# A change to a kernel

A Trainium2 kernel in raw Bass for eight cores. Each change is traced through the code before it is run; then its result is given, and at the end why.

## The inputs

From the reference program:

~~~python
D_MODEL = 1024
BATCH = 8
SEQ = 2048
DEPTH = 2
DEC_BATCH = 128
DEC_SEQ = 1
PAST_LEN = 16384
D_MIX = D_MODEL
D_A = 3 * D_MIX // 8
D_C = 3 * D_MIX // 8
D_B = D_MIX - D_A - D_C
POOL_WINDOWS = (2, 4, 8, 16)
N_POOL_GROUPS = len(POOL_WINDOWS)
POOL_GROUP_DIM = D_B // N_POOL_GROUPS
POOL_STATE = max(POOL_WINDOWS) - 1
CONV_A_WIDTH = 31
CONV_C_WIDTH = 3
D_IN = 2 * D_A + D_B + 3 * D_C
D_FF = 4 * D_MODEL
D_PLE = 256
EPS = 1e-6
def setup_inputs(seed: int = 0) -> dict:
    key = jax.random.key(seed)
    ks = jax.random.split(key, 32)
    f32 = jnp.float32
    nrm = lambda k, shape, s: jax.random.normal(k, shape, f32) * s
    return {
        "x_prompt": nrm(ks[0], (BATCH, SEQ, D_MODEL), 1.0),
        "x_sample": nrm(ks[1], (DEC_BATCH, DEC_SEQ, D_MODEL), 1.0),
        "state_conv_a": nrm(ks[2], (DEPTH, DEC_BATCH, CONV_A_WIDTH - 1, D_A), 1.0),
        "state_pool": nrm(ks[3], (DEPTH, DEC_BATCH, POOL_STATE, D_B), 1.0),
        "state_conv_c": nrm(ks[4], (DEPTH, DEC_BATCH, CONV_C_WIDTH - 1, D_C), 1.0),
        "p_prompt": nrm(ks[5], (DEPTH, BATCH, SEQ, D_PLE), 1.0),
        "p_sample": nrm(ks[6], (DEPTH, DEC_BATCH, DEC_SEQ, D_PLE), 1.0),
        "norm_mix_g": 1.0 + nrm(ks[7], (DEPTH, D_MODEL), 0.05),
        "w_in": nrm(ks[8], (DEPTH, D_MODEL, D_IN), D_MODEL ** -0.5),
        "conv_a_w": nrm(ks[9], (DEPTH, CONV_A_WIDTH, D_A), CONV_A_WIDTH ** -0.5),
        "conv_a_b": nrm(ks[10], (DEPTH, D_A), 0.02),
        "ln_a_g": 1.0 + nrm(ks[11], (DEPTH, D_A), 0.05),
        "ln_a_b": nrm(ks[12], (DEPTH, D_A), 0.02),
        "pool_w": nrm(ks[13], (DEPTH, N_POOL_GROUPS, POOL_GROUP_DIM, POOL_GROUP_DIM), POOL_GROUP_DIM ** -0.5),
        "pool_scale": 1.0 + nrm(ks[14], (DEPTH, D_B), 0.1),
        "conv_c_w": nrm(ks[15], (DEPTH, CONV_C_WIDTH, D_C), CONV_C_WIDTH ** -0.5),
        "w_out": nrm(ks[16], (DEPTH, D_MIX, D_MODEL), D_MIX ** -0.5),
        "norm_mlp_g": 1.0 + nrm(ks[17], (DEPTH, D_MODEL), 0.05),
        "w_up": nrm(ks[18], (DEPTH, D_MODEL, D_FF), D_MODEL ** -0.5),
        "w_down": nrm(ks[19], (DEPTH, D_FF, D_MODEL), D_FF ** -0.5),
        "norm_ple_g": 1.0 + nrm(ks[20], (DEPTH, D_MODEL), 0.05),
        "w_ple_gate": nrm(ks[21], (DEPTH, D_MODEL, D_MODEL), D_MODEL ** -0.5),
        "w_ple_proj": nrm(ks[22], (DEPTH, D_PLE, D_MODEL), D_PLE ** -0.5),
        "final_norm_g": 1.0 + nrm(ks[23], (D_MODEL,), 0.05),
    }
~~~

## The kernel

This version passes the check below. Parts that the changes do not touch are left out, as marked.

~~~python
import numpy as np
from contextlib import ExitStack
import concourse.bass as bass
import concourse.mybir as mybir
from concourse.bass_utils import run_bass_kernel_spmd
F32 = mybir.dt.float32
BF16 = mybir.dt.bfloat16
ALU = mybir.AluOpType
AF = mybir.ActivationFunctionType
AX = mybir.AxisListType
NCORES = 8
D = 1024
# ... lines 13 to 20 left out
DEPTH = 2
EPS = 1e-6
WIN = (2, 4, 8, 16)
NSLOT = 8
# ... lines 25 to 29 left out
P_CAB, P_LNG, P_LNB, P_PSC, P_CCW, P_QB, P_QG, P_QH, NPARAM = 56, 62, 68, 74, 78, 96, 144, 192, 240
class Tile:
    def __init__(self, idx, seg, li, s0, ph, ns=0):
        self.idx, self.li, self.s0, self.ph, self.ns = idx, li, s0, ph, ns
        self.lo, self.wp = s0 * 128, ph * 128
        self.w, self.h0 = self.wp + ns, seg * 1024 + s0 * 128
SEG_TILES = [
    [Tile(0, 0, 0, 0, 4), Tile(1, 0, 1, 4, 4)],
    [Tile(2, 1, 0, 0, 3), Tile(3, 1, 1, 3, 3), Tile(4, 1, 2, 6, 2, NS_TOK)],
]
PASSES = [(l, seg) for l in range(DEPTH) for seg in range(2)]
LAST = len(PASSES) - 1
def phase_order(ph, n, tiles, s_tail=0, r_head=0):
# ... lines 43 to 45 left out
    for t in tiles:
        out += [(ph, m, t) for m in (tail[::-1] if t is tiles[-1] else tail)]
    return out
def norm_tiles(n):
    return SEG_TILES[PASSES[n + 1][1]] if n < LAST else SEG_TILES[0]
def pass_steps(n):
    l, seg = PASSES[n]
# ... lines 53 to 59 left out
    if n > 0:
        ups = [i for i, s in enumerate(main) if s[0] == "up"][0]
        main[ups:ups] = [("gate", m, t) for m in (6, 7) for t in SEG_TILES[PASSES[n - 1][1]]]
    after = [[] for _ in range(len(main) + 1)]
# ... lines 64 to 71 left out
    seen = {}
    for i, (ph, m, t) in enumerate(main):
        if ph in norm_of and (ph != "ple" or n == LAST):
# ... lines 75 to 86 left out
            if done and kind == "ple" and n == LAST:
                for c in range(8):
                    at = main.index(("ple", c // 2, tiles[t.li - 1])) if t.li else place
# ... lines 90 to 120 left out
def later_steps(n):
    tiles, past = SEG_TILES[PASSES[n][1]], SEG_TILES[PASSES[n - 1][1]]
# ... lines 123 to 139 left out
    def inc(self, name, *key, by=1):
        self.now[name] = self.now.get(name, 0) + by
        self.made[(name,) + key] = self.now[name]
        return self.sem(name), by
# ... lines 144 to 150 left out
    def wait_ge(self, name, *key):
        v = self.marks.value((name,) + key)
        if self.past.get(name, 0) < v:
            self.eng.wait_ge(self.marks.sem(name), v)
            self.past[name] = v
# ... lines 156 to 165 left out
class Builder:
# ... lines 167 to 176 left out
    def declare(self):
# ... lines 178 to 187 left out
        self.wd = {
            "w_in": di("w_in", [DEPTH, 17, 128, 1024]), "w_out": di("w_out", [DEPTH, 8, 128, 1024]),
# ... lines 190 to 202 left out
    def alloc(self):
        nc, sb = self.nc, self.sb
        self.M = Marks(nc, self.es, self.counted)
# ... lines 206 to 209 left out
        at = {"R": 0}
        def carve(home, shape, dt, lo=None):
# ... lines 212 to 214 left out
            if lo is None:
# ... lines 216 to 227 left out
        self.MIX = carve("R", [8, SEGW], BF16)
# ... lines 229 to 242 left out
        self.STA = carve("R", [3, 48], F32)
        self.STU = carve("R", [2, 32], F32)
        self.STV = carve("R", [3, 18], F32)
        self.SCC = carve("R", [3, NS_TOK, 2], F32)
        self.FQ = [self.N[:, 4 + i // 2, (i % 2) * 512:(i % 2) * 512 + 512] for i in range(8)]
        self.PPL = self.N[:, 0:4, 0:512].rearrange("p i (k c) -> p i k c", k=4)
        self.WS = [sb("WS%d" % i, [128, 8, 128], BF16) for i in range(NSLOT)]
# ... lines 250 to 257 left out
        self.CAWT = sb("CAWT", [128, 3, 31], F32)
        self.YAH = sb("YAH", [128, 3, NS_TOK], F32)
        self.SSS = sb("SSS", [128, 2, NS_TOK], F32)
# ... lines 261 to 269 left out
        self.INVW = sb("INVW", [128, 2], F32)
        self.INVC = sb("INVC", [128, 2, 8, 2], F32)
        self.FIX = sb("FIX", [128, 8, 2], F32)
        self.RS = sb("RS", [128, SEGW], F32)
        self.ACC = self.RS[:, 0:512].rearrange("p (q m) -> p q m", q=4)
# ... lines 275 to 278 left out
        self.YAS = small[:, 0:48].rearrange("p (a b) -> p a b", a=3)
        self.TAS = small[:, 48:96].rearrange("p (a b) -> p a b", a=3)
        self.LNS = small[:, 128:160].rearrange("p (a b) -> p a b", a=2)
        self.SMT = small[:, 160:192].rearrange("p (a b) -> p a b", a=2)
        self.YSS = self.SQ[1][:, 384:432].rearrange("p (a b) -> p a b", a=3)
# ... lines 284 to 288 left out
        self.worder, self.wdone = [], {}
        self.rings()
    def rings(self):
# ... lines 292 to 300 left out
        for n, (l, seg) in enumerate(PASSES):
            for what, kind, m, t in A_STEPS[n]:
                if what == "a":
                    sig(("glu", n, m, t.idx), ("glu", n, m, t.idx))
# ... lines 305 to 323 left out
    def mix_order(self, n):
        seg = PASSES[n][1]
        tiles = SEG_TILES[seg]
        def gates(*ms):
            return [("gate", m, t) for m in ms for t in SEG_TILES[PASSES[n - 1][1]]] if n else []
# ... lines 329 to 338 left out
    def slot(self, i):
        return self.WS[i % NSLOT] if i >= 0 else self.WX[-1 - i]
    def u_rows(self, n):
        return self.UTW[n == 0][0:2]
    def v_rows(self, n, j):
        return self.V0 if n == 0 and j == 0 else self.V
    def window_rows(self, n):
        return self.UTW[n == 0][2:4]
    def col(self, at):
        return self.PRM[:, at:at + 1]
    def gain(self, kind, n, c):
        l = PASSES[n][0]
        if kind == "mlp":
            return self.col(P_GMLP + l * 8 + c)
        if kind == "ple":
            return self.col(P_GPLE + l * 8 + c)
        if kind == "fin" or n == LAST:
            return self.col(P_GFIN + c)
        return self.col(P_GMIX + PASSES[n + 1][0] * 8 + c)
    def root(self, kind, n, t):
        if kind == "mlp" or kind == "fin" and t.li == 0:
            return self.RS[:, t.lo:t.lo + t.w]
        return self.PB[self.bank_of[("ss", kind, n, t.idx)]][:, 0:t.w]
    def pe_program(self):
        nc, M = self.nc, self.M
        pe = Side(M, nc.tensor)
        holder, rest, slots, open_ = [None] * 8, list(range(8)), {}, {}
        def bank(key, freed_by, keep=False):
# ... lines 367 to 369 left out
            if holder[b] is not None:
# ... lines 371 to 374 left out
        def weight(name, n, i):
            key = (name, n, i)
            if name == "w_in" and n == 0 and i >= 8:
                pe.wait_ge("wx%d" % (i - 8))
                return 7 - i
            if key not in slots:
                slots[key] = len(self.worder)
                self.worder.append(key)
                pe.wait_ge("w%d" % (slots[key] % NSLOT), slots[key])
# ... lines 384 to 439 left out
        def a_step(n, what, kind, m, t):
# ... lines 441 to 444 left out
            elif what == "a":
                sg, sv = weight("w_in", n, 3 + m), weight("w_in", n, m)
                ag = ("ag", n, m, t.idx), ("sg", n, m, t.idx), sg
                av = ("av", n, m, t.idx), ("glu", n, m, t.idx), sv
                if n == 0 and m == 0 and t is SEG_TILES[0][1]:
# ... lines 450 to 454 left out
            elif what == "u":
                us = [(("u", n, i, t.idx), ("us", n, i, t.idx), weight("w_in", n, 6 + i)) for i in range(2 if n == 0 else 0)]
                if n > 0:
                    project(("u", n, m, t.idx), ("us", n, m, t.idx), weight("w_in", n, 6 + m), mix_rows(n, t), t.w)
                elif m == 0:
                    side_by_side(us, fresh_rows(t), t.w, range(8), "all")
            elif what == "gate":
                gate(n - 1, m, t, False)
        def conv(n, g):
            pb = bank(("conv", n, g), ("yq", n, g))
            pe.wait_ge("diag", PASSES[n][0], g // 2)
# ... lines 466 to 472 left out
            ins.then_inc(*M.inc("mm", "conv", n, g))
# ... lines 474 to 494 left out
        def ln_sums_samples(n):
            pb = bank(("ln_ss", n), ("xm_s", n))
            pe.wait_ge("ya_s", n, 2)
            for j in range(3):
                ins = nc.tensor.matmul(pb[:, 0:16], self.ONF[:], self.YAS[:, j, :], start=(j == 0), stop=(j == 2))
            ins.then_inc(*M.inc("mm", "ln_ss", n))
            pb = bank(("ln_qs", n), ("var_s", n))
            pe.wait_ge("ys_s", n, 2)
            for j in range(3):
                ins = nc.tensor.matmul(pb[:, 0:16], self.ONB[:], self.YSS[:, j, :], start=(j == 0), stop=(j == 2))
            ins.then_inc(*M.inc("mm", "ln_qs", n))
        def pool_map(n, tiles):
            for i in range(2):
                for t in tiles:
                    pb = bank(("pool", n, i, t.idx), ("mix_b", n, i, t.idx))
                    pe.wait_ge("pld", n, i)
                    if t.ns:
                        pe.wait_ge("pls", n, i)
                    nc.tensor.matmul(pb[:, 0:t.w], self.PW[:, PASSES[n][0], i, :], self.MIX[:, 3 + i, t.lo:t.lo + t.w],
                                     start=True, stop=True).then_inc(*M.inc("mm", "pool", n, i, t.idx))
        def gates(n, *ms):
            for m in ms if n >= 0 else []:
                for t in SEG_TILES[PASSES[n][1]]:
                    gate(n, m, t, False)
        def mixing(n, seg):
            tiles = SEG_TILES[seg]
            def cc(j, t):
                project(("cc", n, j, t.idx), ("cc", n, j, t.idx), weight("w_in", n, 11 + j), mix_rows(n, t), t.w)
            def cx(j, t):
                project(("cx", n, j, t.idx), ("v", n, j, t.idx), weight("w_in", n, 14 + j), mix_rows(n, t), t.w)
# ... lines 525 to 527 left out
            for g in range(6):
                conv(n, g)
                if g >= 2:
                    ln_sums(n, g - 2)
            for j in range(3):
                for t in tiles:
                    if n > 0 or j > 0:
                        cc(j, t)
                    if j == 0 and t is tiles[0]:
# ... lines 537 to 539 left out
                    if j == 0 and t is tiles[0]:
# ... lines 541 to 548 left out
                for t in tiles:
                    project(("cb", n, j, t.idx), ("mix_c", n, j, t.idx), weight("w_in", n, 8 + j), mix_rows(n, t), t.w)
            gates(n - 1, 2, 3, 4, 5)
        def out_rows(n, t):
            def rows(k):
                if k < 3:
                    pe.wait_ge("mix_a%d" % k, n)
                    if t.ns:
# ... lines 557 to 559 left out
                else:
                    pe.wait_ge("mix_c", n, k - 5, t.idx)
                return self.MIX[:, k, t.lo:t.lo + t.w]
            return rows
        def out(n, m, t):
            tiles = SEG_TILES[PASSES[n][1]]
# ... lines 566 to 569 left out
            elif m == 0 and t in tiles[:2]:
                if t is tiles[0]:
# ... lines 572 to 576 left out
        def up(n, m, t):
# ... lines 578 to 580 left out
            if t is SEG_TILES[PASSES[n][1]][0] and m < UP_HEAD:
# ... lines 582 to 629 left out
        def step(n, what, kind, m, t):
# ... lines 631 to 642 left out
            elif what == "ple":
                gate(n, m, t, t is SEG_TILES[PASSES[n][1]][0])
# ... lines 645 to 647 left out
        for n, (l, seg) in enumerate(PASSES):
# ... lines 649 to 656 left out
    def act_program(self):
        nc, M = self.nc, self.M
# ... lines 659 to 662 left out
        def ring(bufs, of, key):
            i, held = of[key]
            if held is not None:
# ... lines 666 to 687 left out
        def u_copy(n, i, t):
            pb = psum("u", n, i, t.idx)
            ins = nc.scalar.copy(self.u_rows(n)[i][:, t.s0:t.s0 + t.ph, 2:130], pb[:, 0:t.wp].rearrange("p (s m) -> p s m", s=t.ph))
            if t.ns:
                ins = nc.scalar.copy(self.STU[:, i, 16:32], pb[:, t.wp:t.w])
            ins.then_inc(*M.inc("us", n, i, t.idx))
# ... lines 694 to 709 left out
        def silu(n, l, j):
            act.wait_ge("xn", n, j)
            for q in range(j * 8, j * 8 + 8):
                ins = nc.scalar.activation(self.YQ[:, q, :], self.YQ[:, q, :], AF.Identity, bias=self.col(P_QH + l * 24 + q),
                                           scale=self.col(P_QG + l * 24 + q))
# ... lines 715 to 719 left out
        def silu_samples(n, l):
            act.wait_ge("xn_s", n)
            for j in range(3):
                ya = self.YAS[:, j, :]
                nc.scalar.activation(ya, ya, AF.Identity, bias=self.LNH[:, 6 + l * 3 + j:7 + l * 3 + j],
                                     scale=self.LNH[:, l * 3 + j:l * 3 + j + 1]).then_inc(*M.inc("xg_s", n, j))
                act.wait_ge("xg_s", n, j)
                nc.scalar.activation(self.TAS[:, j, :], ya, AF.Tanh).then_inc(*M.inc("th_s", n, j))
# ... lines 728 to 731 left out
        def mixing(n, l, seg):
            for what, j, t in self.mix_order(n):
# ... lines 734 to 750 left out
                elif what == "pool":
                    for i in range(2):
                        for tt in SEG_TILES[seg]:
                            nc.scalar.activation(self.MIX[:, 3 + i, tt.lo:tt.lo + tt.w], psum("pool", n, i, tt.idx)[:, 0:tt.w],
                                                 AF.Copy, scale=self.col(P_PSC + l * 2 + i)).then_inc(*M.inc("mix_b", n, i, tt.idx))
        def step(n, what, kind, m, t):
# ... lines 757 to 764 left out
            elif what == "up":
                if PASSES[n][1] == 1:
# ... lines 767 to 770 left out
            elif what in ("ple", "gate"):
                ple_tanh(n if what == "ple" else n - 1, m, t)
                if what == "ple" and m == 7 and t is SEG_TILES[1][-1]:
# ... lines 774 to 780 left out
        for n, (l, seg) in enumerate(PASSES):
            for what, kind, m, t in A_STEPS[n]:
                if what == "sq":
                    square(kind, n - 1, m, t)
                elif what == "norm":
# ... lines 786 to 788 left out
                    if n == 0 or t is SEG_TILES[PASSES[n - 1][1]][-1]:
                        warm(AF.Tanh)
                elif what == "a":
                    pb = psum("ag", n, m, t.idx)
                    s = ring(self.SIG, self.sig_of, ("glu", n, m, t.idx))
# ... lines 794 to 803 left out
    def dve_program(self):
        nc, M = self.nc, self.M
# ... lines 806 to 810 left out
        def chained(ins):
            count[0] += 1
            ins.then_inc(*M.inc("own", count[0]))
            dve.wait_ge("own", count[0])
        def scaled(kind, n, c, t, out):
            dve.wait_ge("rs", kind, n, t.idx)
            return nc.vector.scalar_tensor_tensor(out, self.H[:, c, t.h0:t.h0 + t.w], self.gain(kind, n, c),
                                                  self.root(kind, n, t), op0=ALU.mult, op1=ALU.mult)
        def normed(kind, n, c, t):
            buf = self.N if kind == "nx" else self.NP
            if kind == "nx":
                dve.wait_ge(*h_label(kind, n, c, t))
            scaled(kind, n, c, t, buf[:, c, t.lo:t.lo + t.w]).then_inc(*M.inc("n", kind, n, c, t.idx))
        def final(kind, n, c, t):
            scaled(kind, n, c, t, self.H[:, c, t.h0:t.h0 + t.w]).then_inc(*M.inc("fo", kind, n, c, t.idx))
        def build_diag(l, j, half=None):
            q, nq = (j * 8, 8) if half is None else (j * 8 + 4 * half, 4)
            ins = nc.vector.tensor_tensor(self.DG[:, q:q + nq, :, :].rearrange("p q d (r c) -> p (q d r) c", c=16),
                                          self.MSK[:].unsqueeze(1).broadcast_to([128, nq * 40, 16]),
                                          self.WT[:, q * 40:(q + nq) * 40].unsqueeze(2).broadcast_to([128, nq * 40, 16]), op=ALU.mult)
            if half != 0:
                ins.then_inc(*M.inc("diag", l, j))
        def past(n, seg):
            if seg == 0:
                ins = nc.vector.memset(self.GQ[:, :, 0:4], 0.0)
            else:
                ins = nc.vector.tensor_copy(self.GQ[:, :, 0:4], self.GC[:])
            ins.then_inc(*M.inc("glu_past", n))
        def glu(n, j, t):
            s = self.SIG[self.sig_of[("glu", n, j, t.idx)][0]]
            dve.wait_ge("sg", n, j, t.idx)
            av = psum("av", n, j, t.idx)
            if PASSES[n][1] == 1:
                nc.vector.scalar_tensor_tensor(
                    self.STA[:, j, t.s0 * 4:(t.s0 + t.ph) * 4].rearrange("p (s m) -> p s m", s=t.ph),
                    s[:, 0:t.wp].rearrange("p (s m) -> p s m", s=t.ph)[:, :, 124:128], 1.0,
                    av[:, 0:t.wp].rearrange("p (s m) -> p s m", s=t.ph)[:, :, 124:128], op0=ALU.add, op1=ALU.mult)
            if t.ns:
                nc.vector.scalar_tensor_tensor(self.STA[:, j, 32:48], s[:, t.wp:t.w], 1.0, av[:, t.wp:t.w],
# ... lines 850 to 865 stand in the diff
                rows = self.HIST[:, j % 2, :, :]
                chained(nc.vector.tensor_tensor(rows, rows, self.CAWT[:, j, 0:30].unsqueeze(1).broadcast_to([128, 16, 30]),
                                                op=ALU.mult))
                ins = nc.vector.tensor_reduce(self.YAH[:, j, :], rows, axis=AX.X, op=ALU.add)
            for i in range(2 if part else 0):
                for h in range(2):
                    ins = nc.vector.tensor_reduce(self.SSS[h * 64:(h + 1) * 64, i, :],
                                                  self.SPL[h * 64:(h + 1) * 64, i, :, 15 - (WIN[2 * i + h] - 1):15],
                                                  axis=AX.X, op=ALU.add)
            ins.then_inc(*M.inc("hist", n, part))
            dve.wait_ge("hist", n, part)
        def conv_out(n, l, g):
            nc.vector.tensor_tensor(self.YQ[:, g * 4:g * 4 + 4, :], psum("conv", n, g)[:].rearrange("p (q m) -> p q m", q=4),
                                    self.PRM[:, P_QB + l * 24 + g * 4:P_QB + l * 24 + g * 4 + 4].unsqueeze(2).broadcast_to([128, 4, 128]),
                                    op=ALU.add).then_inc(*M.inc("yq", n, g))
        def variance(n):
            dve.wait_ge("m2", n)
            nc.vector.scalar_tensor_tensor(self.RSTD, psum("ln_q", n)[:, 0:128], float(D) / DA, self.M2, op0=ALU.mult,
                                           op1=ALU.subtract).then_inc(*M.inc("var", n))
        def centred(n, j):
            y = self.YQ[:, j * 8:j * 8 + 8, :]
            mean = psum("ln_s", n)[:, 0:128]
            nc.vector.tensor_tensor(y, y, mean.unsqueeze(1).broadcast_to([128, 8, 128]), op=ALU.subtract).then_inc(*M.inc("xm", n, j))
        def normalised(n, j):
            y = self.YQ[:, j * 8:j * 8 + 8, :]
            dve.wait_ge("rstd", n)
            dve.wait_ge("xm", n, j)
            nc.vector.tensor_tensor(y, y, self.RSTD.unsqueeze(1).broadcast_to([128, 8, 128]), op=ALU.mult).then_inc(*M.inc("xn", n, j))
        def gated_a(n, j):
            dve.wait_ge("th", n, j)
            nc.vector.scalar_tensor_tensor(self.YM[:, j * 8:j * 8 + 8, :], self.T[:], 1.0, self.YQ[:, j * 8:j * 8 + 8, :],
                                           op0=ALU.add, op1=ALU.mult).then_inc(*M.inc("ym", n, j))
        def samples_centred(n):
            dve.wait_ge("m2_s", n)
            mean = psum("ln_ss", n)[:, 0:16]
            nc.vector.scalar_tensor_tensor(self.LNS[:, 1, :], psum("ln_qs", n)[:, 0:16], float(D) / DA, self.LNS[:, 0, :],
                                           op0=ALU.mult, op1=ALU.subtract).then_inc(*M.inc("var_s", n))
            nc.vector.tensor_tensor(self.YAS[:], self.YAS[:], mean.unsqueeze(1).broadcast_to([128, 3, 16]), op=ALU.subtract
                                    ).then_inc(*M.inc("xm_s", n))
        def samples_norm(n):
            dve.wait_ge("xm_s", n)
            dve.wait_ge("rstd_s", n)
            nc.vector.tensor_tensor(self.YAS[:], self.YAS[:], self.LNS[:, 1, :].unsqueeze(1).broadcast_to([128, 3, 16]), op=ALU.mult
                                    ).then_inc(*M.inc("xn_s", n))
        def samples_gated(n):
            for j in range(3):
# ... lines 912 to 924 stand in the diff
            sums = self.window_rows(n)[1]
            out = self.MIX[:, 3 + i, 0:1024].rearrange("p (s m) -> p s m", s=8)
            ins = nc.vector.scalar_tensor_tensor(out, sums[:, :, 2:130], self.INVW[:, i:i + 1], u[:, :, 2:130],
                                                 op0=ALU.mult, op1=ALU.subtract)
            if seg == 0:
                chained(ins)
                chained(nc.vector.tensor_tensor(self.FIX[:], sums[:, :, 2:4], self.INVC[:, i, :, :], op=ALU.mult))
                ins = nc.vector.tensor_tensor(out[:, :, 0:2], self.FIX[:], u[:, :, 2:4], op=ALU.subtract)
            ins.then_inc(*M.inc("pld", n, i))
        def gated_x(n, j, t):
            cc = self.SIG[self.sig_of[("cc", n, j, t.idx)][0]]
            dve.wait_ge("cc", n, j, t.idx)
            cx = psum("cx", n, j, t.idx)
            if t.ns:
                nc.vector.tensor_tensor(self.STV[:, j, 2:18], cx[:, t.wp:t.w], cc[:, t.wp:t.w], op=ALU.mult)
            cx, cc = (a[:, 0:t.wp].rearrange("p (s m) -> p s m", s=t.ph) for a in (cx, cc))
            nc.vector.tensor_tensor(self.v_rows(n, j)[:, 2 + t.s0:2 + t.s0 + t.ph, :], cx, cc, op=ALU.mult).then_inc(*M.inc("v", n, j, t.idx))
        def conv_c(n, l, seg, j):
            conv_c_rows(n, l, seg, j)
            conv_c_products(n, seg, j)
        def conv_c_rows(n, l, seg, j):
            w0, w1, w2 = (self.col(P_CCW + l * 9 + k * 3 + j) for k in range(3))
            dve.wait_ge("v", n, j, SEG_TILES[seg][-1].idx)
            if seg == 0:
                nc.vector.memset(self.v_rows(n, j)[:, 0:2, 0:1], 0.0)
                nc.vector.tensor_copy(self.VC[:, j, :], self.v_rows(n, j)[:, 8:10, 127])
            else:
                nc.vector.tensor_copy(self.v_rows(n, j)[:, 0:2, 0:1], self.VC[:, j, :].unsqueeze(2))
                nc.vector.tensor_copy(self.STV[:, j, 0:2], self.v_rows(n, j)[:, 8:10, 127]).then_inc(*M.inc("stv", n, j))
            chained(nc.vector.tensor_copy(self.v_rows(n, j)[:, 0:2, 1:128], self.v_rows(n, j)[:, 8:10, 0:127]))
# ... lines 955 to 971 stand in the diff
        def gated_ple(n, m, t):
            g = self.SIG[self.sig_of[("ple", n, m, t.idx)][0]][:, 0:t.w]
            h = self.H[:, m, t.h0:t.h0 + t.w]
            dve.wait_ge("sg_ple", n, m, t.idx)
            nc.vector.scalar_tensor_tensor(g, g, 1.0, psum("pp", n, m, t.idx)[:, 0:t.w], op0=ALU.add, op1=ALU.mult
                                           ).then_inc(*M.inc("gated", n, m, t.idx))
            dve.wait_ge("gated", n, m, t.idx)
            nc.vector.scalar_tensor_tensor(h, g, 0.5, h, op0=ALU.mult, op1=ALU.add).then_inc(*M.inc("h", "ple", n, m, t.idx))
        def gates(n, *ms):
            for m in ms if n >= 0 else []:
                for t in SEG_TILES[PASSES[n][1]]:
                    gated_ple(n, m, t)
        def mixing(n, l, seg):
            tiles = SEG_TILES[seg]
            if n == 0:
                for t in tiles:
                    gated_x(n, 0, t)
                conv_c_rows(n, l, seg, 0)
            for g in range(6):
                if g == 4 and seg == 0:
                    for j in range(3):
                        dve.wait_ge("gq%d" % j, n)
                    nc.vector.tensor_copy(self.GC[:], self.GQ[:, :, 128:132]).then_inc(*M.inc("gc", n))
                if g == 0 and n > 0:
                    dve.wait_ge("pld", n, 0)
# ... lines 997 to 1004 stand in the diff
                dve.wait_ge("gc", n)
            if n > 0:
                gated_x(n, 0, tiles[0])
            variance(n)
            for j in range(3):
                centred(n, j)
            if seg == 1:
                samples_centred(n)
            if n > 0:
                for t in tiles[1:]:
                    gated_x(n, 0, t)
            else:
                conv_c_products(n, seg, 0)
            for j in range(3):
# ... lines 1019 to 1026 stand in the diff
            gated_x(n, 1, tiles[0])
            gated_a(n, 1)
            if n == 0:
                window_means(n, seg, 0)
            for t in tiles[1:]:
                gated_x(n, 1, t)
            conv_c(n, l, seg, 1)
            gated_a(n, 2)
            if seg == 1:
                samples_gated(n)
            for t in tiles:
                gated_x(n, 2, t)
            conv_c(n, l, seg, 2)
            gates(n - 1, 2, 3, 4, 5)
        def step(n, what, kind, m, t):
            l, seg = PASSES[n]
            if what == "np":
                normed(kind, n, m, t)
            elif what == "nm":
                if t is norm_tiles(n)[0] and m == 0:
                    dve.wait_ge("mm", "up", n, 31, SEG_TILES[seg][-1].idx)
                normed(kind, n, m, t)
            elif what == "fo":
                if kind == "nx" or t.li > 0:
                    final(kind, n, m, t)
            elif what == "out":
                h = self.H[:, m, t.h0:t.h0 + t.w]
                nc.vector.tensor_tensor(h, h, psum("out", n, m, t.idx)[:, 0:t.w], op=ALU.add).then_inc(*M.inc("h", "out", n, m, t.idx))
            elif what == "up":
                pb = psum("up", n, m, t.idx)[:, 0:t.w]
                nc.vector.tensor_scalar(pb, pb, 0.0, None, op0=ALU.max).then_inc(*M.inc("relu", n, m, t.idx))
            elif what == "hi":
# ... lines 1059 to 1062 left out
                chained(nc.vector.tensor_tensor(pb, pb, r, op=ALU.mult))
                nc.vector.tensor_tensor(h, h, pb, op=ALU.add).then_inc(*M.inc("h", "down", n, m, t.idx))
                if seg == 0 and t is SEG_TILES[0][-1] and m in (0, 3):
# ... lines 1066 to 1068 left out
                    build_diag(1, m - 1)
            elif what in ("ple", "gate"):
                gated_ple(n if what == "ple" else n - 1, m, t)
        nc.vector.memset(self.CST[:, 0:1], EPS)
        nc.vector.memset(self.CST[:, 1:2], 1.0)
        nc.vector.memset(self.ONB[:], 1.0 / D)
        nc.vector.memset(self.ONF[:], 1.0 / DA).then_inc(*M.inc("consts"))
        for i, (wa, wb) in enumerate(((2, 4), (8, 16))):
            nc.vector.memset(self.INVW[0:64, i:i + 1], 1.0 / wa)
            nc.vector.memset(self.INVW[64:128, i:i + 1], 1.0 / wb)
        for t in range(16):
            ins = nc.vector.memset(self.INVC[:, :, t % 8, t // 8], 1.0 / (t + 1))
        chained(ins)
        for i in range(2):
            ins = nc.vector.tensor_scalar(self.INVC[:, i, :, :], self.INVC[:, i, :, :], self.INVW[:, i:i + 1], None, op0=ALU.max)
        chained(ins)
        dve.wait_ge("prm_in")
        nc.vector.tensor_scalar(self.LNH[:], self.PRM[:, P_LNG:P_LNG + 12], 0.5, None, op0=ALU.mult)
        nc.vector.tensor_scalar(self.PRM[:, P_QG:NPARAM], self.PRM[:, P_QG:NPARAM], 0.5, None, op0=ALU.mult).then_inc(*M.inc("halves"))
        past(0, 0)
        for n, (l, seg) in enumerate(PASSES):
            if n > 0:
                past(n, seg)
            for what, kind, m, t in A_STEPS[n]:
                if what in ("nm", "np"):
                    normed(kind, n - 1, m, t)
                elif what == "gate":
                    if m == 0:
                        gated_ple(n - 1, m, t)
                    if m == 0 and t is SEG_TILES[PASSES[n - 1][1]][-1]:
# ... lines 1099 to 1106 stand in the diff
                    dve.wait_ge("blk_in")
                    chained(nc.vector.tensor_scalar(self.MSK[:], self.MSK[:], 0.5, None, op0=ALU.mult))
                    nc.vector.tensor_scalar(self.BKB[:], self.BKF[:], 1.0 / D, None, op0=ALU.mult)
                    chained(nc.vector.tensor_scalar(self.BKF[:], self.BKF[:], 1.0 / DA, None, op0=ALU.mult))
                    nc.vector.tensor_copy(self.CST[:, 3:4], self.CST[:, 1:2]).then_inc(*M.inc("blocks"))
                    dve.wait_ge("wt_in", 0)
                    build_diag(0, 0)
                if n == 0 and what == "a" and (m, t.li) in ((0, 0), (0, 1), (1, 1)):
                    if t.li == 0:
                        build_diag(0, 1)
                    else:
                        build_diag(0, 2, m)
            mixing(n, l, seg)
            for s in STEPS[n] + (TAIL[n] if n == LAST else []):
                step(n, *s)
    def pool_program(self):
        nc, M = self.nc, self.M
        pool = Side(M, nc.gpsimd)
        count = [0]
        def load(i):
            name, n, at = self.worder[i]
            if i >= NSLOT:
                pool.wait_ge("mm", *self.wdone[i - NSLOT])
            k = 4 if name == "w_pp" else 8
            nc.gpsimd.dma_start(out=self.WS[i % NSLOT][:, 0:k, :],
                                in_=self.wd[name][PASSES[n][0], at].rearrange("p (k n) -> p k n", k=k)
                                ).then_inc(*M.dma("w%d" % (i % NSLOT), i))
        def load_p(n):
            l, seg = PASSES[n]
            if n < 2:
                pool.wait_ge("diag", n, 2)
            pool.wait_ge("pooled", "nx", n, 7, norm_tiles(n)[-1].idx)
            if seg == 0:
                pool.wait_ge("hist", n, 1)
            lo, wide = seg * 1024, SEGW if seg else 1024
            nc.gpsimd.dma_start(out=self.PT[:, :, 0:wide], in_=self.pt[l][:, :, lo:lo + wide]).then_inc(*M.dma("pt_in", n))
        def chained(ins):
            count[0] += 1
            ins.then_inc(*M.inc("pool_own", count[0]))
            pool.wait_ge("pool_own", count[0])
        def windows(n, i):
            l, seg = PASSES[n]
            u, (t2, t4) = self.u_rows(n)[i], self.window_rows(n)
            pool.wait_ge("us", n, i, SEG_TILES[seg][-1].idx)
            if i == 0:
                pool.wait_ge("pld", n, 1)
            if seg == 0:
                nc.gpsimd.memset(u[:, :, 0:2], 0.0)
                nc.gpsimd.tensor_copy(self.UC[:, i, :, :], u[:, :, 128:130])
            else:
                nc.gpsimd.tensor_copy(u[:, :, 0:2], self.UC[:, i, :, :])
                nc.gpsimd.tensor_copy(self.STU[:, i, 0:16].rearrange("p (s m) -> p s m", s=8), u[:, :, 128:130]
                                      ).then_inc(*M.inc("stu", n, i))
            chained(nc.gpsimd.memset(t2[:, 0:1, 0:1], 0.0))
            nc.gpsimd.tensor_tensor(t2[:, 1:8, :], u[:, 1:8, :], u[:, 0:7, :], op=ALU.add)
            chained(nc.gpsimd.tensor_tensor(t2[:, 0, 1:130], u[:, 0, 1:130], u[:, 7, 0:129], op=ALU.add))
            w = slice(64, 128) if i == 0 else slice(0, 128)
            nc.gpsimd.tensor_tensor(t4[w, 2:8, :], t2[w, 2:8, :], t2[w, 0:6, :], op=ALU.add)
            ins = nc.gpsimd.tensor_tensor(t4[w, 0:2, 1:130], t2[w, 0:2, 1:130], t2[w, 6:8, 0:129], op=ALU.add)
            if i == 1:
                chained(ins)
                nc.gpsimd.tensor_tensor(t2[:, 4:8, 1:130], t4[:, 4:8, 1:130], t4[:, 0:4, 1:130], op=ALU.add)
# ... lines 1169 to 1174 stand in the diff
            for g in (2, 3):
                pool.wait_ge("yq", n, g)
                chained(nc.gpsimd.tensor_tensor(self.ACC, self.ACC, self.YQ[:, g * 4:g * 4 + 4, :], op=ALU.add))
            pool.wait_ge("yq", n, 4)
            nc.gpsimd.tensor_tensor(self.ACC, self.ACC, self.YQ[:, 16:20, :], op=ALU.add).then_inc(*M.inc("ln_acc", n))
        def add_squares(kind, n, c, t):
            acc = (self.RS if kind == "mlp" else self.NXS)[:, t.lo:t.lo + t.w]
            sq = self.SQ[self.sq_of[(kind, n, c, t.idx)][0]][:, 0:t.w]
            pool.wait_ge("sq", kind, n, c, t.idx)
            if kind == "nx" and c == 0 and n == 0:
                pool.wait_ge("diag", 0, 2)
            if kind == "nx" and c == 0 and n > 0:
                pool.wait_ge("mm", "pp", n - 1, 7, SEG_TILES[PASSES[n - 1][1]][-1].idx)
            if c == 0:
                ins = nc.gpsimd.tensor_copy(acc, sq)
            else:
                pool.wait_ge("pooled", kind, n, c - 1, t.idx)
                ins = nc.gpsimd.tensor_tensor(sq if c == 7 else acc, acc, sq, op=ALU.add)
            ins.then_inc(*M.inc("pooled", kind, n, c, t.idx))
        added = {}
        for n in range(LAST + 1):
            behind = 0
            for what, kind, m, t in STEPS[n]:
                if what in ("out", "up"):
                    behind = max(behind, self.worder.index(("w_" + what, n, m)) + NSLOT)
                elif what == "sq" and kind in POOLED:
                    added.setdefault(behind, []).append((kind, n, m, t))
        pool.wait_ge("x_in0_t0")
        for i in range(NSLOT):
            load(i)
        nc.gpsimd.dma_start(out=self.PW[:], in_=self.pw).then_inc(*M.dma("pw_in"))
        pool.wait_ge("x_in3_t1")
        for at in (11, 14, 8, 12, 15, 9, 13, 16, 10):
            nc.gpsimd.dma_start(out=self.WX[at - 8], in_=self.wd["w_in"][0, at].rearrange("p (k n) -> p k n", k=8)
                                ).then_inc(*M.dma("wx%d" % (at - 8)))
        begin = [self.worder.index(("w_in", n, 6)) for n in range(LAST + 1)]
        for i in range(NSLOT, len(self.worder)):
            name, n, at = self.worder[i]
            if name == "w_down" and at == 24:
                load_p(n)
            if name == "w_down" and at == 8 and n == LAST:
                pool.wait_ge("mm", "up", n, 31, SEG_TILES[PASSES[n][1]][-1].idx)
                for k in range(4):
                    nc.gpsimd.dma_start(out=self.PPL[:, k, :, :], in_=self.wd["w_pp"][PASSES[n][0], k].rearrange("p (k n) -> p k n", k=4)
                                        ).then_inc(*M.dma("last_pp"))
            if i - 10 in begin:
                windows(begin.index(i - 10), 1)
            if i - 14 in begin:
# ... lines 1223 to 1229 stand in the diff
        for what, kind, m, t in STEPS[LAST] + TAIL[LAST]:
            if what == "fo" and kind == "fin" and t.li == 0:
                pool.wait_ge("rs", kind, LAST, t.idx)
                h = self.H[:, m, t.h0:t.h0 + t.w]
                chained(nc.gpsimd.tensor_tensor(h, h, self.root(kind, LAST, t), op=ALU.mult))
                nc.gpsimd.tensor_scalar(h, h, self.gain(kind, LAST, m), None, op0=ALU.mult
                                        ).then_inc(*M.inc("fo_pool", kind, LAST, m, t.idx))
    def sp_program(self):
        nc, M = self.nc, self.M
        sp = Side(M, nc.sync)
        def load_x(t):
            for c in range(0, 8, 1 if t.idx else 2):
                nc.sync.dma_start(out=self.H[:, c, t.h0:t.h0 + t.w], in_=self.xt[:, c, t.h0:t.h0 + t.w]
                                  ).then_inc(*(M.dma("x_in%d_t%d" % (c, t.idx)) if t.idx < 2 else M.dma("x_in_t%d" % t.idx)))
        def shuffle_out(n, j):
            sp.wait_ge("glu", n, j, SEG_TILES[PASSES[n][1]][-1].idx)
            nc.sync.dma_start(out=self.gd[n, j].rearrange("(s p m) -> p s m", s=8, p=128),
                              in_=self.MIX[:, j, 0:1024].rearrange("p (s m) -> p s m", s=8)).then_inc(*M.dma("gd%d" % j, n))
        def shuffle_in(n, j):
            sp.wait_ge("gd%d" % j, n)
            nc.sync.dma_start(out=self.GQ[:, j * 8:j * 8 + 8, 4:132], in_=self.gd[n, j].rearrange("(p q m) -> p q m", p=128, q=8)
                              ).then_inc(*M.dma("gq%d" % j, n))
        def shuffle_back(n, j):
            yd = self.yd[n, j]
            sp.wait_ge("ym", n, j)
            nc.sync.dma_start(out=yd.rearrange("(p q m) -> p q m", p=128, q=8), in_=self.YM[:, j * 8:j * 8 + 8, :]
                              ).then_inc(*M.dma("yd", n, j))
            sp.wait_ge("yd", n, j)
            nc.sync.dma_start(out=self.MIX[:, j, 0:1024].rearrange("p (s m) -> p s m", s=8),
                              in_=yd.rearrange("(s p m) -> p s m", s=8, p=128)).then_inc(*M.dma("mix_a%d" % j, n))
        def new_states(n, l):
            sp.wait_ge("stu", n, 1)
            nc.sync.dma_start(out=self.npp[l], in_=self.STU[:, :, 0:16]).then_inc(*M.dma("so_out", n, 2))
            nc.sync.dma_start(out=self.npn[l], in_=self.STU[:, :, 16:32]).then_inc(*M.dma("so_out", n, 3))
            sp.wait_ge("stv", n, 2)
            sp.wait_ge("v", n, 2, SEG_TILES[1][-1].idx)
            nc.sync.dma_start(out=self.ncp[l], in_=self.STV[:, :, 0:2]).then_inc(*M.dma("so_out", n, 4))
            nc.sync.dma_start(out=self.ncn[l], in_=self.STV[:, :, 2:18]).then_inc(*M.dma("so_out", n))
# ... lines 1268 to 1272 left out
        for n, (l, seg) in enumerate(PASSES):
            if seg == 1:
                sp.wait_ge("mm", "down", n - 1, 7, SEG_TILES[0][-1].idx)
                nc.sync.dma_start(out=self.SCC[:], in_=self.scct[l]).then_inc(*M.dma("st_in", n))
# ... lines 1277 to 1282 left out
            if seg == 1:
                sp.wait_ge("ya_s", n, 2)
                nc.sync.dma_start(out=self.nap[l], in_=self.STA[:, :, 0:32]).then_inc(*M.dma("so_out", n, 0))
                nc.sync.dma_start(out=self.nan[l], in_=self.STA[:, :, 32:48]).then_inc(*M.dma("so_out", n, 1))
# ... lines 1287 to 1297 left out
            if seg == 0:
                sp.wait_ge("pooled", "nx", n, 7, norm_tiles(n)[-1].idx)
                if n == 2:
                    sp.wait_ge("ya_s", 1, 2)
                nc.sync.dma_start(out=self.CAWT[:], in_=self.caw[:, l]).then_inc(*M.dma("hist_in", n, "w"))
# ... lines 1303 to 1339 left out
def kernel(x_prompt, x_sample, state_conv_a, state_pool, state_conv_c, p_prompt, p_sample,
           norm_mix_g, w_in, conv_a_w, conv_a_b, ln_a_g, ln_a_b, pool_w, pool_scale, conv_c_w,
# ... lines 1342 to 1376 left out
    shared = {
# ... lines 1378 to 1380 left out
        "w_in": slots(w_in, 1), "w_out": slots(w_out, 1), "w_up": slots(w_up, 1), "w_down": slots(w_down, 4),
# ... lines 1382 to 1416 left out
~~~

## The check

Each version is built for the chip and then run in the instruction-level simulator with its race detector on. The run must end, and the outputs must be finite and agree with the reference within bounds. A version can fail by a data race, a semaphore race, a deadlock, NaN or inf, wrong values, a read of memory that it has not written, or a refusal by the build. The simulator fills memory that was never written with NaN and refuses most reads of bytes that still belong to an earlier tile.

## Change 1, to the kernel above

~~~diff
--- before.py
+++ after.py
@@ -850,16 +850,6 @@
                                                op0=ALU.add, op1=ALU.mult)
             nc.vector.scalar_tensor_tensor(self.MIX[:, j, t.lo:t.lo + t.wp], s[:, 0:t.wp], 1.0, av[:, 0:t.wp],
                                            op0=ALU.add, op1=ALU.mult).then_inc(*M.inc("glu", n, j, t.idx))
-        def states(n, l, j):
-            dve.wait_ge("glu", n, j, SEG_TILES[1][-1].idx)
-            chained(nc.vector.tensor_scalar(self.STA[:, j, :], self.STA[:, j, :], 0.5, None, op0=ALU.mult))
-            chained(nc.vector.scalar_tensor_tensor(self.YAS[:, j, :], self.STA[:, j, 32:48], self.CAWT[:, j, 30:31],
-                                                   self.YAH[:, j, :], op0=ALU.mult, op1=ALU.add))
-            nc.vector.tensor_scalar(self.YAS[:, j, :], self.YAS[:, j, :], self.col(P_CAB + l * 3 + j), None, op0=ALU.add
-                                    ).then_inc(*M.inc("ya_s", n, j))
-            dve.wait_ge("ya_s", n, j)
-            nc.vector.tensor_tensor(self.YSS[:, j, :], self.YAS[:, j, :], self.YAS[:, j, :], op=ALU.mult
-                                    ).then_inc(*M.inc("ys_s", n, j))
         def histories(n, part):
             dve.wait_ge("hist_in", n, part)
             for j in (0, 1) if part == 0 else (2,):
@@ -912,13 +902,6 @@
                 dve.wait_ge("th_s", n, j)
                 nc.vector.scalar_tensor_tensor(self.MIX[:, j, 1024:1040], self.TAS[:, j, :], 1.0, self.YAS[:, j, :],
                                                op0=ALU.add, op1=ALU.mult).then_inc(*M.inc("mix_as", n, j))
-        def pool_samples(n):
-            for i in range(2):
-                dve.wait_ge("us", n, i, SEG_TILES[1][-1].idx)
-                chained(nc.vector.tensor_tensor(self.SMT[:, 0, :], self.SSS[:, i, :], self.STU[:, i, 16:32], op=ALU.add))
-                nc.vector.scalar_tensor_tensor(self.MIX[:, 3 + i, 1024:1040], self.SMT[:, 0, :], self.INVW[:, i:i + 1], self.STU[:, i, 16:32],
-                                               op0=ALU.mult, op1=ALU.subtract).then_inc(*M.inc("pls", n, i))
-                dve.wait_ge("pls", n, i)
         def window_means(n, seg, i):
             u = self.u_rows(n)[i]
             dve.wait_ge("tw", n, i)
@@ -955,17 +938,12 @@
             acc = self.RS[:, 0:1024].rearrange("p (s m) -> p s m", s=8)
             chained(nc.vector.tensor_scalar(acc, self.v_rows(n, j)[:, 2:10, :], w2, None, op0=ALU.mult))
             chained(nc.vector.scalar_tensor_tensor(acc, self.v_rows(n, j)[:, 1:9, :], w1, acc, op0=ALU.mult, op1=ALU.add))
-            ins = nc.vector.scalar_tensor_tensor(acc, self.v_rows(n, j)[:, 0:8, :], w0, acc, op0=ALU.mult, op1=ALU.add)
-            if seg == 1:
-                v0, v1, v2 = self.SCC[:, j, :, 0], self.SCC[:, j, :, 1], self.STV[:, j, 2:18]
-                a = self.RS[:, 1024:1040]
-                chained(nc.vector.tensor_scalar(a, v2, w2, None, op0=ALU.mult))
-                chained(nc.vector.scalar_tensor_tensor(a, v1, w1, a, op0=ALU.mult, op1=ALU.add))
-                ins = nc.vector.scalar_tensor_tensor(a, v0, w0, a, op0=ALU.mult, op1=ALU.add)
-            chained(ins)
+            chained(nc.vector.scalar_tensor_tensor(acc, self.v_rows(n, j)[:, 0:8, :], w0, acc, op0=ALU.mult, op1=ALU.add))
         def conv_c_products(n, seg, j):
             for t in SEG_TILES[seg]:
                 cb = psum("cb", n, j, t.idx)
+                if t.ns:
+                    dve.wait_ge("conv_s", n, j)
                 nc.vector.tensor_tensor(self.MIX[:, 5 + j, t.lo:t.lo + t.w], cb[:, 0:t.w], self.RS[:, t.lo:t.lo + t.w], op=ALU.mult
                                         ).then_inc(*M.inc("mix_c", n, j, t.idx))
             dve.wait_ge("mix_c", n, j, SEG_TILES[seg][-1].idx)
@@ -997,8 +975,6 @@
                 conv_out(n, l, g)
                 if n > 0 and g < len(SEG_TILES[1 - seg]):
                     gated_ple(n - 1, 1, SEG_TILES[1 - seg][g])
-                if seg == 1 and g == 4:
-                    states(n, l, 2)
                 if n == 0 and g == 3:
                     window_means(n, seg, 1)
             if seg == 0:
@@ -1019,8 +995,6 @@
                 normalised(n, j)
             if seg == 1:
                 samples_norm(n)
-            if seg == 1:
-                pool_samples(n)
             if n > 0:
                 conv_c(n, l, seg, 0)
             gated_a(n, 0)
@@ -1099,8 +1073,6 @@
                         window_means(n, seg, 0)
                 elif what == "a":
                     glu(n, m, t)
-                    if seg == 1 and t is SEG_TILES[1][-1] and m < 2:
-                        states(n, l, m)
                     if n > 0 and t is SEG_TILES[seg][-1] and m == 1:
                         window_means(n, seg, 1)
                 if n == 0 and what == "nm" and m == 7 and t is SEG_TILES[0][0]:
@@ -1169,6 +1141,39 @@
                 chained(nc.gpsimd.tensor_tensor(t2[:, 0:4, 1:130], t4[:, 0:4, 1:130], t4[:, 4:8, 0:129], op=ALU.add))
                 nc.gpsimd.tensor_tensor(t4[64:128, :, 2:130], t2[64:128, :, 2:130], t2[64:128, :, 1:129], op=ALU.add)
             nc.gpsimd.tensor_copy(t4[0:64, :, 2:130], t2[0:64, :, 2:130]).then_inc(*M.inc("tw", n, i))
+        def states(n, l, j):
+            ya = self.YAS[:, j, :]
+            pool.wait_ge("glu", n, j, SEG_TILES[1][-1].idx)
+            chained(nc.gpsimd.tensor_scalar(self.STA[:, j, :], self.STA[:, j, :], 0.5, None, op0=ALU.mult))
+            chained(nc.gpsimd.tensor_scalar(ya, self.STA[:, j, 32:48], self.CAWT[:, j, 30:31], None, op0=ALU.mult))
+            chained(nc.gpsimd.tensor_tensor(ya, ya, self.YAH[:, j, :], op=ALU.add))
+            nc.gpsimd.tensor_scalar(ya, ya, self.col(P_CAB + l * 3 + j), None, op0=ALU.add).then_inc(*M.inc("ya_s", n, j))
+            pool.wait_ge("ya_s", n, j)
+            nc.gpsimd.tensor_tensor(self.YSS[:, j, :], ya, ya, op=ALU.mult).then_inc(*M.inc("ys_s", n, j))
+            pool.wait_ge("ys_s", n, j)
+        def pool_samples(n):
+            for i in range(2):
+                mean = self.SMT[:, 0, :]
+                pool.wait_ge("us", n, i, SEG_TILES[1][-1].idx)
+                chained(nc.gpsimd.tensor_tensor(mean, self.SSS[:, i, :], self.STU[:, i, 16:32], op=ALU.add))
+                chained(nc.gpsimd.tensor_scalar(mean, mean, self.INVW[:, i:i + 1], None, op0=ALU.mult))
+                nc.gpsimd.tensor_tensor(self.MIX[:, 3 + i, 1024:1040], mean, self.STU[:, i, 16:32], op=ALU.subtract
+                                        ).then_inc(*M.inc("pls", n, i))
+                pool.wait_ge("pls", n, i)
+        def conv_samples(n, l, j):
+            w0, w1, w2 = (self.col(P_CCW + l * 9 + k * 3 + j) for k in range(3))
+            a, b = self.RS[:, 1024:1040], self.SMT[:, 1, :]
+            pool.wait_ge("v", n, j, SEG_TILES[1][-1].idx)
+            if j:
+                pool.wait_ge("mix_c", n, j - 1, SEG_TILES[1][-1].idx)
+            chained(nc.gpsimd.tensor_scalar(a, self.STV[:, j, 2:18], w2, None, op0=ALU.mult))
+            for v, w in ((self.SCC[:, j, :, 1], w1), (self.SCC[:, j, :, 0], w0)):
+                chained(nc.gpsimd.tensor_scalar(b, v, w, None, op0=ALU.mult))
+                ins = nc.gpsimd.tensor_tensor(a, a, b, op=ALU.add)
+                if w is w1:
+                    chained(ins)
+            ins.then_inc(*M.inc("conv_s", n, j))
+            pool.wait_ge("conv_s", n, j)
         def add_conv(n):
             pool.wait_ge("yq", n, 1)
             chained(nc.gpsimd.tensor_tensor(self.ACC, self.YQ[:, 0:4, :], self.YQ[:, 4:8, :], op=ALU.add))
@@ -1223,7 +1228,17 @@
                 windows(begin.index(i - 14), 0)
             for conv in range(1, LAST + 1):
                 if i == self.worder.index(("w_in", conv, 11)) + NSLOT:
+                    if PASSES[conv][1] == 1:
+                        pool.wait_ge("tw", conv, 0)
+                        for j in range(3):
+                            states(conv, PASSES[conv][0], j)
+                        pool_samples(conv)
                     add_conv(conv)
+                for j in range(3 * PASSES[conv][1]):
+                    if i == self.worder.index(("w_in", conv, 8 + j)) + NSLOT:
+                        if j == 0:
+                            pool.wait_ge("st_in", conv)
+                        conv_samples(conv, PASSES[conv][0], j)
             load(i)
             for squares in added.get(i, []):
                 add_squares(*squares)
~~~

### Trace

1. The hunks, in the diff's order.
- `states` leaves the Vector program (STA, YAS, YAH, CAWT, YSS; marks `ya_s`, `ys_s`).
- `pool_samples` leaves it (SMT, SSS, STU, MIX columns 1024:1040; mark `pls`).
- `conv_c_rows` loses its `seg == 1` block on RS[:, 1024:1040]; `conv_c_products` gains a wait on `conv_s` for the tile with samples.
- Four call sites go: `states(n, l, 2)` at g == 4, `pool_samples(n)`, `states(n, l, m)` after `glu`, with their `seg == 1` tests.
- `states`, `pool_samples` and `conv_samples` enter the Pool program; SMT[:, 1, :] is scratch and `conv_s` is new.
- The weight loop calls them at `index(("w_in", conv, 11)) + NSLOT` and `index(("w_in", conv, 8 + j)) + NSLOT`, before `load(i)`.

2. Legality. No new Pool operand is in PSUM: STA, YAS, YSS, YAH, CAWT, SSS, STU, SCC, STV, RS, SMT, INVW, MIX and PRM are all SBUF. The Trainium skill's PSUM page forbids GpSimd only there. Scalars are [128, 1] (`CAWT[:, j, 30:31]`, `INVW[:, i:i + 1]`, `self.col`), the form the Pool already uses for `gain`. The old fused `scalar_tensor_tensor` is split into `tensor_scalar` and `tensor_tensor`. Shapes are [128, 16], or [128, 48] for the STA scaling. Legal.

3. Arithmetic. `states`: 0.5·STA, times tap 30, plus YAH, plus bias, then the square: as before. `pool_samples`: (SSS + u)·INVW − u: as before. `conv_samples`: a = v2·w2; the first trip takes SCC[..., 1] with w1, the second SCC[..., 0] with w0. `if w is w1` compares the same Python object, so the first sum is chained and the last carries `conv_s`. The result is w2·v2 + w1·v1 + w0·v0. Values agree.

4. Dependences inside the Pool. The Trainium skill's GPSIMD page says consecutive Pool instructions are no barrier between cores. Here each dependent pair has a `chained` or a named wait: in `states` three chained operations, then `ya_s` is waited for before the square; in `pool_samples` two chained operations, then `pls`. In `conv_samples` b is rewritten by the second trip only after the first sum, which is chained. SMT[:, 0, :] is rewritten for i = 1 after the wait on `pls` of i = 0. Closed.

5. Are STA, YAH, SSS and CAWT ready for the Pool? `states` waits for `glu` of tile 4; the STA writes precede that incrementing instruction on the Vector queue, which is strict FIFO. YAH and SSS come from `histories`, which ends with `hist`; `load_p` of the segment-0 pass waits `pool.wait_ge("hist", n, 1)`, before pass 1 or pass 3 reaches `states`. CAWT is read by `histories` under `hist_in`, so the same wait carries it. PRM and INVW are settled before any `glu`. STU samples are behind `us`, which `pool_samples` waits for. Closed.

6. Can the next writers overtake the Pool's reads? CAWT is reloaded under `sp.wait_ge("ya_s", 1, 2)` at n == 2, and the tap read precedes that increment. YAH is rewritten by Vector in pass 2; Vector has by then waited for `m2_s`, behind `ln_ss`, behind `ya_s`. SSS: `pool_map` waits for `pls`, and the `out` results that Vector reads later come after it. SP's STA stores wait for `ya_s` of j = 2, and each j's scaling is chained earlier on the Pool. Closed.

7. YAS across engines. `samples_centred` on Vector no longer has Vector's own `ya_s` behind it. It waits for `m2_s` and reads `psum("ln_qs", n)`. PE's `ln_ss` waits for `ya_s` of 2 and `ln_qs` for `ys_s` of 2, so both the Pool's write and its read of YAS for the square end before YAS is overwritten. The lines producing `m2_s` are left out, but the `ln_qs` read alone gives the order.

8. RS[:, 1024:1040]. Pool writes it for j = 0 after `v` of tile 4. Its other users are the MLP root of tile 4 (columns 768:1040) and the products. Pass 1 has only pass 0's tiles behind it, below 1024. In pass 3 the last readers are pass 1's, far back on Vector's queue. For j = 1, 2 the line `pool.wait_ge("mix_c", n, j - 1, SEG_TILES[1][-1].idx)` holds the write behind the previous read. Vector reads columns 768:1040 only after `conv_s`. ACC covers 0:512, disjoint. Closed.

9. SCC and STV. `pool.wait_ge("st_in", conv)` stands before j = 0 and covers all three. STV[:, j, 2:18] is written just before the `v` increment of the same tile. `conv_c_rows` writes STV columns 0:2 only. Closed.

10. SMT[:, 1, :] has no printed earlier use. `small` is defined on a line left out; the offsets (192 fp32 words, then YSS at bf16 column 384 of SQ[1]) suggest it is part of SQ[1]. Does that make the later lifetime dangerous? The next squares follow `out`, which needs `mix_c` of j = 2, which needs `conv_s` of j = 2. At the start, `load(i - 1)` has waited for the matmul of the weight preceding w_in 11, behind this pass's norms. No conflict on the printed lines.

11. Does the Pool block itself at `states`? `pool.wait_ge("tw", conv, 0)` needs `windows(conv, 0)` issued earlier, at begin + 14. Between w_in 6 and w_in 11 come 7 and the six weights of the `a` steps, so index(11) is at least begin + 8 and the call falls at begin + 16 or later. It comes after, and it waits only for what the Pool already issued.

12. Does PE wait on Pool while Pool waits on PE? At i = index(11) + 8 the weights through index(11) + 7 have been issued, and the last load needed only the weight before 11. `states` needs `glu` and `pool_samples` needs `us`, both from the A steps. The conv loop of PE is printed and has no sample sums, so `ln_sums_samples` and `pool_map` come in the lines near the first `cc`, or in the three left-out lines before the loop. The old Vector order (state 2 at g == 4, `pool_samples` after `samples_norm`) excludes a place before the convs. `add_conv` afterwards waits for `yq`, which needs no new Pool work. No cycle.

13. The conv samples, j = 0, 1, 2. At index(8 + j) + 8 the Pool has the earlier weights consumed and waits for `v` of j and `mix_c` of j − 1. `v` of j needs `cx`, whose weight precedes 8 + j. `mix_c` of j − 1 needs `conv_s` of j − 1, which the Pool issued earlier, and `cb` of j − 1. For j = 2 Vector reaches `gated_x(n, 2, t)` before `gates`, so no later weight is required. Vector's wait for `conv_s` then ends. No cycle.

14. Vector after the removals. The main convolution keeps a chained write per step and `mix_c` still guards RS. V is reused after the last accumulation, still chained. `conv_s`, `ya_s`, `ys_s` and `pls` each have one incrementing engine, in program order, so no wait can be met by a different increment.

15. Weighing. No certain fault appears. The riskiest new access is the Pool's write of RS[:, 1024:1040] next to Vector's product, closed by the `mix_c` wait on the Pool and `dve.wait_ge("conv_s", n, j)`. The residue is the left-out home of `small` and the left-out PE lines. A pass is forecast.

Verdict before the run: it passes the check (chance of passing: 83 in 100).

### Result

The version passed the check. It also gave the right result on a Trainium2 chip.

## Why change 1 passed

A near version failed with a data race:

~~~text
RaceCondition: Serialization hazard (Pool instruction with Q7 core 0 reading SBUF partitions 64-79 then Pool instruction with Q7 core 4 reading SBUF partitions 64-79): the earlier instruction is Pool instruction #186 and engine Pool is only synchronized with Pool instructions through #184 when the current instruction issues; two Q7 cores both reading, or both writing, the same 16 SBUF partitions at the same time can corrupt data and hang the Pool engine (seen on trn2 hardware). Make the Pool engine wait for the earlier instruction's completion before it issues the current one.
Earlier instruction:
[cut]
~~~

From that version to this one:

~~~diff
--- before.py
+++ after.py
@@ -1230,4 +1230,5 @@
                 if i == self.worder.index(("w_in", conv, 11)) + NSLOT:
                     if PASSES[conv][1] == 1:
+                        pool.wait_ge("tw", conv, 0)
                         for j in range(3):
                             states(conv, PASSES[conv][0], j)
~~~

The exposed place is the hand-over from `windows(n, 0)` to `states` on the Pool. For i == 0, `w = slice(64, 128)`, so the two `t4[w, ...]` operations start at partition 64, and the cores are counted from there: core 0 reads 64-79. `states` starts with `self.STA[:, j, :]`, all 128 partitions, where core 4 reads 64-79. The printed message makes two cores reading the same 16 partitions a hazard although no data depends on it; the rule comes from the message.

`pool.wait_ge("glu", ...)` did not order this, as the near run shows. The added `pool.wait_ge("tw", conv, 0)` does: `tw` is raised by the copy that follows the `t4[w, ...]` operations, each Q7 core is strict FIFO, and an instruction completes when all eight cores have.

The message says core 0 then core 4, with #186 unsynchronized past #184. That likely means the chained `t2` operation as #184 and the second `t4[w, ...]` operation as #186, against the first operation of `states`; the pair is not named.

Before the change the next Pool compute step was `add_conv`. Its `yq` wait follows Vector's `dve.wait_ge("pld", n, 0)`, and `window_means` waits for `tw` first. The passing version also ran right on the chip.

The trace in hindsight. The forecast was right. Step 11 met the deciding line but tested it only for deadlock, and step 4 looked only at dependent pairs, so the real hazard was never closed.

Step 1 is false: "Four call sites go"; three do, `states(n, l, 2)`, `pool_samples(n)` and `states(n, l, m)`. Step 8 is false: "Its other users are the MLP root of tile 4 (columns 768:1040) and the products"; `add_squares` of kind "mlp" also writes RS there.

Steps 11 and 12 rested on the left-out order of steps and PE lines, step 10 on a guess about `small`. The pass and the chip run settle these doubts for this version's schedules.

To carry over. When work moves to the Pool, check the partition starts of neighbouring Pool instructions: a full-width operation after one starting at partition 64 needs a wait that covers the earlier one, or an explicit drain, even where no data is shared.
